# A change to a kernel

A Trainium2 kernel in Tile. Each change is traced through the code before it is run; then its result is given, and at the end why.

## The inputs

From the reference program:

~~~python
D_MODEL = 1024
BATCH = 1
SEQ = 512
DEPTH = 1
DEC_BATCH = 1
DEC_SEQ = 512
PAST_LEN = 128
MIX_WIDTH = D_MODEL
ATTN_HEAD_DIM = 64
ATTN_WIDTH = MIX_WIDTH // 2
ATTN_HEADS = ATTN_WIDTH // ATTN_HEAD_DIM
ATTN_KV_HEADS = 2
ATTN_GROUP = ATTN_HEADS // ATTN_KV_HEADS
KV_WIDTH = ATTN_KV_HEADS * ATTN_HEAD_DIM
WINDOW = 128
BLOCK = 128
RET_WIDTH = MIX_WIDTH - ATTN_WIDTH
RET_HEAD_DIM = 128
RET_HEADS = RET_WIDTH // RET_HEAD_DIM
RET_CHUNK = 128
D_FF = 4 * D_MODEL
N_MOD = 6
EPS = 1e-6
NEG_INF = -1e30
IN_SIZES = (ATTN_WIDTH, KV_WIDTH, KV_WIDTH, RET_WIDTH, RET_WIDTH, RET_WIDTH, RET_WIDTH)
IN_WIDTH = sum(IN_SIZES)
IN_OFFSETS = tuple(int(o) for o in np.cumsum(IN_SIZES)[:-1])
kernel_name = "hymba_swa_retention_adaln_encoder"
_drawn_inputs = setup_inputs
def setup_inputs(seed: int = 0) -> dict:
    key = jax.random.key(seed)
    ks = jax.random.split(key, 16)
    f32 = jnp.float32
    base_decay = jnp.log(jnp.exp2(5.0 + jnp.arange(RET_HEADS, dtype=f32)) - 1.0)
    return {
        "x_prompt": jax.random.normal(ks[0], (BATCH, SEQ, D_MODEL), f32),
        "x_sample": jax.random.normal(ks[1], (DEC_BATCH, DEC_SEQ, D_MODEL), f32),
        "c_prompt": jax.random.normal(ks[2], (BATCH, D_MODEL), f32),
        "c_sample": jax.random.normal(ks[3], (DEC_BATCH, D_MODEL), f32),
        "w_ada": jax.random.normal(ks[4], (DEPTH, D_MODEL, N_MOD * D_MODEL), f32) * 0.02,
        "b_ada": jax.random.normal(ks[5], (DEPTH, N_MOD * D_MODEL), f32) * 0.01,
        "norm1_g": 1.0 + 0.02 * jax.random.normal(ks[6], (DEPTH, D_MODEL), f32),
        "w_in": jax.random.normal(ks[7], (DEPTH, D_MODEL, IN_WIDTH), f32) * D_MODEL ** -0.5,
        "attn_sink": 0.5 * jax.random.normal(ks[8], (DEPTH, ATTN_HEADS), f32),
        "ret_decay_fwd": base_decay[None] + 0.1 * jax.random.normal(ks[9], (DEPTH, RET_HEADS), f32),
        "ret_decay_bwd": base_decay[None] + 0.1 * jax.random.normal(ks[10], (DEPTH, RET_HEADS), f32),
        "w_out": jax.random.normal(ks[11], (DEPTH, MIX_WIDTH, D_MODEL), f32) * MIX_WIDTH ** -0.5,
        "norm2_g": 1.0 + 0.02 * jax.random.normal(ks[12], (DEPTH, D_MODEL), f32),
        "w_mlp1": jax.random.normal(ks[13], (DEPTH, D_MODEL, D_FF), f32) * D_MODEL ** -0.5,
        "w_mlp2": jax.random.normal(ks[14], (DEPTH, D_FF, D_MODEL), f32) * D_FF ** -0.5,
        "final_g": 1.0 + 0.02 * jax.random.normal(ks[15], (D_MODEL,), f32),
    }
def setup_inputs(seed=0):
    import zlib
    import numpy as np
    out = dict(_drawn_inputs(seed))
    spreads = {}
    factors = {'b_ada': 3.116, 'norm1_g': 6.945, 'attn_sink': 8.0, 'norm2_g': 4.995, 'final_g': 2.829}
    for name, (base, spread) in spreads.items():
        noise = np.random.default_rng([zlib.crc32(name.encode()), seed]).standard_normal(out[name].shape)
        drawn = base * np.exp(spread * noise) if base else spread * noise
        out[name] = __import__('jax').numpy.asarray(drawn.astype(out[name].dtype))
    for name, factor in factors.items():
        out[name] = (out[name] * factor).astype(out[name].dtype)
    return out
~~~

## The kernel

This version passes the check below. Parts that the changes do not touch are left out, as marked.

~~~python
import math
from contextlib import ExitStack
import concourse.bass as bass
import concourse.tile as tile
from concourse import mybir
from concourse.masks import make_identity
from concourse._compat import with_exitstack
F32 = mybir.dt.float32
F32R = mybir.dt.float32r
BF16 = mybir.dt.bfloat16
AF = mybir.ActivationFunctionType
ALU = mybir.AluOpType
P = 128
NB = 2
S = 512
D = 1024
KC = D // P
NT = S // P
EPS = 1e-6
FF = 4096
AH, AHD = 8, 64
RH, RHD = 4, 128
MASKED = 1e34
N_R4 = 32
@with_exitstack
def trunk_kernel(ctx, tc, x0, x1, c0, c1, w_ada, b_ada, norm1_g, w_in, attn_sink, decay_f, decay_b,
# ... lines 27 to 32 left out
    const = ctx.enter_context(tc.tile_pool(name="const", bufs=1))
    front = ExitStack()
    work = front.enter_context(tc.tile_pool(name="work", bufs=1))
    banks_open = ExitStack()
    psum = banks_open.enter_context(tc.tile_pool(name="psum", bufs=1, space=bass.MemoryType.PSUM))
    mixer = ExitStack()
    mwork = mixer.enter_context(tc.tile_pool(name="mwork", bufs=1))
    x2s = tc.dram_tile((NB * S, D), F32, name="x2s")
    gates = tc.dram_tile((2 * NB, D), F32, name="gates")
    def mm_bank(name):
        return psum.tile([P, 512], F32, tag="mm", name=name, bufs=3)
    def aux_bank(name):
        return psum.tile([P, 512], F32, tag="aux", name=name, bufs=5)
    def r4(name, dtype=F32R):
        return work.tile([P, 2, 512], dtype, tag="r4", name=name, bufs=N_R4)
    def r4f(name):
        return r4(name, F32).rearrange("p a n -> p (a n)")
    def f2(name, dtype=F32):
        return work.tile([P, 512], dtype, tag="f2", name=name, bufs=8)
    def junk(name):
        return work.tile([P, 1024], BF16, tag="f2", name=name, bufs=8)
    def small(shape, name, tag="small", bufs=24):
        return work.tile(shape, F32, tag=tag, name=name, bufs=bufs)
    def f(ap):
        return ap.bitcast(F32)
    spare_ws = object()
    in_order = tc.keep_in_program_order
    def pin(start):
        before = {}
        for i in list(nc.cur_bb.bb.instructions)[start:]:
            if i.engine in before:
                tc.add_manual_dep(i, before[i.engine].name, mybir.DependencyInfo(
                    mybir.DependencyClass.NoSync, mybir.DependencyReason.DATA), reason="order")
            before[i.engine] = i
    def raw_unit(src, name, spare=False):
        t = r4f(f"raw_{name}") if spare else work.tile([P, 1024], F32, tag="raw", name=f"raw_{name}", bufs=3)
        n = src.shape[1] * src.shape[2]
        nc.sync.dma_start(t[:, :n].rearrange("p (a n) -> p a n", n=src.shape[2]), src)
        return t
    def split_high(t, name, pool=None):
        if pool is spare_ws:
            w = [r4(f"w{s}_{name}").rearrange("p a n -> p (a n)") for s in "hl"]
        else:
            w = [(pool or work).tile([P, 1024], F32R, tag="ws", name=f"w{s}_{name}", bufs=4) for s in "hl"]
        nc.scalar.copy(w[0], t)
        return w
    def split_unit(src, name, lo_engine, pool=None):
        t = raw_unit(src, name)
        w = split_high(t, name, pool)
        lo_engine.tensor_sub(w[1], t, f(w[0]))
        return [x.rearrange("p (a n) -> p a n", n=src.shape[2]) for x in w]
    kept = {}
    def keep_unit(key, w):
        d = kept[key] = tc.dram_tile((P, 2, 1024), F32, name=f"kept_{key}")
        for s in range(2):
            nc.sync.dma_start(d[:, s, :], f(w[s]).rearrange("p a n -> p (a n)"))
    def kept_unit(key, name, n, lows=None):
        w = []
        for s in range(2):
            pool, tag, bufs = ((work, "ws", 4), lows or (work, "raw", 3))[s]
            t = pool.tile([P, 1024], F32R, tag=tag, name=f"w{'hl'[s]}_{name}", bufs=bufs)
            nc.sync.dma_start(f(t), kept[key][:, s, :])
            w.append(t.rearrange("p (a n) -> p a n", n=n))
        return w
    def cols_unit(wt, k0, nk, col, n):
        return wt[k0 * P:(k0 + nk) * P, col:col + n].rearrange("(k p) n -> p k n", p=P)
    def mm3(ps, lhs, rhs, start, stop):
        nc.tensor.matmul(ps, lhs[0], rhs[0], start=start, stop=False)
        nc.tensor.matmul(ps, lhs[0], rhs[1], start=False, stop=False)
        nc.tensor.matmul(ps, lhs[1], rhs[0], start=False, stop=stop)
    ident = const.tile([P, P], F32, name="ident")
    make_identity(nc, ident)
    ones_r = const.tile([P, P], F32R, name="ones_r")
    ones_f = f2("ones_f")
    nc.vector.memset(ones_f[:, :P], 1.0)
    nc.vector.tensor_copy(ones_r, ones_f[:, :P])
    pairing = const.tile([4, 2], F32, name="pairing")
    nc.vector.tensor_tensor(pairing, ident[:4, 0:2], ident[:4, 2:4], ALU.add)
    neghalf = const.tile([P, 4], F32, name="neghalf")
    nc.vector.memset(neghalf, -0.5)
    def load_x_tile(b, t):
        xt = r4f(f"x_{b}_{t}")
        in_order(nc.sync.dma_start(xt, xin[b][t * P:(t + 1) * P, :]))
        return xt
    xt0 = [load_x_tile(0, t) for t in range(2)]
    rows = const.tile([80, P], F32, name="rows")
    for r0, src in ((0, c0[0]), (8, c1[0]), (16, norm1_g[0]), (24, norm2_g[0]), (32, b_ada)):
        n = src.shape[0] // P
        in_order(nc.sync.dma_start(rows[r0:r0 + n, :], src.rearrange("(r p) -> r p", p=P)))
    dec = const.tile([P, 2, RH], F32, name="dec")
    nc.gpsimd.dma_start(dec[:, 0, :], decay_f.broadcast_to([P, RH]))
    nc.gpsimd.dma_start(dec[:, 1, :], decay_b.broadcast_to([P, RH]))
    sink = const.tile([P, AH], F32, name="sink")
    nc.gpsimd.dma_start(sink, attn_sink.broadcast_to([P, AH]))
    cols = const.tile([P, 80], F32, name="cols")
    gcol = (cols[:, 16:24], cols[:, 24:32])
    bcol = cols[:, 32:80]
    cact = const.tile([P, KC, NB], F32, name="cact")
    c4 = const.tile([P, KC, 4], F32R, name="c4")
    onep = const.tile([P, KC], F32, name="onep")
    def conditioning():
# ... lines 134 to 136 left out
        th = small([P, 16], "cth")
        nc.scalar.activation(th, cols[:, 0:16], AF.Tanh, scale=0.5)
        yield
        nc.vector.scalar_tensor_tensor(cact.rearrange("p k b -> p b k"), th.rearrange("p (b k) -> p b k", b=NB), 1.0,
                                       cols[:, 0:16].rearrange("p (b k) -> p b k", b=NB), ALU.add, ALU.mult)
        nc.vector.tensor_scalar(cact, cact, 0.5, None, ALU.mult)
        yield
        nc.vector.tensor_scalar(onep, bcol[:, KC:2 * KC], 1.0, None, ALU.add)
        nc.vector.tensor_copy(c4[:, :, 0:2], cact)
        nc.vector.tensor_sub(c4[:, :, 2:4], cact, f(c4[:, :, 0:2]))
        yield
    mod_a = [const.tile([P, KC, NB], F32, name=f"mod_a{i}") for i in range(2)]
    mod_s = [const.tile([P, KC, NB], F32, name=f"mod_s{i}") for i in range(2)]
    def finish_mod(which, is_scale, k0, nk, m):
        base = (which * 3 + (1 if is_scale else 0)) * KC
        for b in range(NB):
            bc = bcol[:, base + k0:base + k0 + nk]
            if is_scale:
                dst = mod_a[which][:, k0:k0 + nk, b]
                nc.vector.scalar_tensor_tensor(dst, m[b], 1.0, bc, ALU.add, ALU.add)
                nc.vector.tensor_tensor(dst, dst, gcol[which][:, k0:k0 + nk], ALU.mult)
            else:
                nc.vector.tensor_tensor(mod_s[which][:, k0:k0 + nk, b], m[b], bc, ALU.add)
    def first_mod(is_scale, kc, m):
        if is_scale:
            nc.vector.tensor_scalar(mod_a[0][:, kc, :], m, onep[:, kc:kc + 1], gcol[0][:, kc:kc + 1], ALU.add, ALU.mult)
        else:
            nc.vector.tensor_scalar(mod_s[0][:, kc, :], m, bcol[:, kc:kc + 1], None, ALU.add)
    def ada_sums(name, ws, done, stops=(), paired=False):
        split = isinstance(ws[0], list)
        m = 4 if split else NB
        pm = aux_bank(f"pm_{name}")
        out = pm[:m, :256].rearrange("p (c n) -> p c n", c=2)
        for kk in range(KC):
            kh, k = divmod(kk, 4)
            sides = [(c4, w) for w in ws[kh]] if split else [(cact, ws[kh].rearrange("p (c k n) -> p c k n", c=2, n=P))]
            for s, (c_, w) in enumerate(sides):
                nc.tensor.matmul(out, c_[:, kk, :], w[:, :, k, :], start=(kk == 0 and s == 0),
                                 stop=(kk == KC - 1 and s == len(sides) - 1))
            if kk in stops:
                yield
        mr = small([4, 256], f"mr_{name}", tag="mr", bufs=2)
        nc.scalar.copy(mr[:m, :], pm[:m, :256])
        yield
        pt = aux_bank(f"pmt_{name}")
        for c in range(2):
            mc = mr[:m, c * P:(c + 1) * P]
            if paired:
                nc.tensor.matmul(pt[:, c * 2:c * 2 + 2], mc, pairing, start=True, stop=True)
            else:
                nc.tensor.transpose(pt[:, c * m:c * m + m], mc, ident[:m, :m])
        if split and not paired:
            m4 = small([P, 2, 4], f"m4_{name}")
            nc.vector.tensor_copy(m4.rearrange("p c s -> p (c s)"), pt[:, 0:8])
            ms = small([P, 2, 2], f"ms_{name}")
            nc.vector.tensor_tensor(ms, m4[:, :, 0:2], m4[:, :, 2:4], ALU.add)
        else:
            ms = pt[:, 0:4].rearrange("p (c b) -> p c b", c=2)
        for c in range(2):
            done(c, ms[:, c, :])
        yield
    def ada_partial(col, name, acc):
        for b in range(NB):
            acc.append(f2(f"adacc_{name}_{b}"))
        for kq in range(4):
            t = raw_unit(cols_unit(w_ada, kq * 2, 2, col, 512), f"ada2_{name}_{kq}")
            for k in range(2):
                kk = kq * 2 + k
                for b in range(NB):
                    src = t[:, k * 512:(k + 1) * 512]
                    cb = cact[:, kk, b:b + 1]
                    if kk == 0:
                        nc.scalar.activation(acc[b], src, AF.Copy, scale=cb)
                    elif b == 0:
                        nc.vector.scalar_tensor_tensor(acc[b], src, cb, acc[b], ALU.mult, ALU.add)
                    else:
                        pr = f2(f"adap_{name}_{kk}")
                        nc.scalar.activation(pr, src, AF.Copy, scale=cb)
                        nc.gpsimd.tensor_tensor(acc[b], acc[b], pr, ALU.add)
            yield
    def ada_columns(which, is_scale):
        base = which * 3 + (1 if is_scale else 0)
        for cg in range(2):
            acc = []
            yield from ada_partial(base * D + cg * 512, f"c{base}_{cg}", acc)
            yield
            m = []
            for b in range(NB):
                pt = aux_bank(f"pact_{base}_{cg}_{b}")
                for c in range(4):
                    nc.tensor.transpose(pt[:, c * P:(c + 1) * P], acc[b][:, c * P:(c + 1) * P], ident)
                mt = small([P, 4], f"mt_{base}_{cg}_{b}")
                nc.vector.tensor_reduce(mt, pt.rearrange("p (c q) -> p c q", q=P), mybir.AxisListType.X, ALU.add)
                m.append(mt)
            finish_mod(which, is_scale, cg * 4, 4, m)
    def ada_gate(which):
        base = which * 3 + 2
        for cg in range(2):
            cs = slice(cg * 512, (cg + 1) * 512)
            acc = []
            yield from ada_partial(base * D + cg * 512, f"g{base}_{cg}", acc)
            br = f2(f"br_{base}_{cg}")
            nc.sync.dma_start(br[0:1, :], b_ada[base * D + cg * 512:base * D + (cg + 1) * 512].rearrange("(o d) -> o d", o=1))
            sps = []
            for b in range(NB):
                nc.vector.tensor_tensor(acc[b][0:1, :], acc[b][0:1, :], br[0:1, :], ALU.add)
                sp = [f2(f"adsp_{base}_{cg}_{b}_{i}", F32R) for i in range(2)]
                nc.scalar.copy(sp[0], acc[b])
                nc.vector.tensor_sub(sp[1], acc[b], f(sp[0]))
                sps.append(sp)
            yield
            for b in range(NB):
                sp = sps[b]
                pg = aux_bank(f"pg_{base}_{cg}_{b}")
                nc.tensor.matmul(pg[0:2, :], ones_r[:, 0:2], sp[0], start=True, stop=False)
                nc.tensor.matmul(pg[0:2, :], ones_r[:, 0:2], sp[1], start=False, stop=True)
                nc.scalar.copy(acc[b][0:1, :], pg[0:1, :])
                nc.gpsimd.dma_start(gates[which * NB + b:which * NB + b + 1, cs], acc[b][0:1, :])
    def gate_row(which, b, cs):
        g_ = f2(f"gate_{which}_{b}_{cs.start}")
        n = cs.stop - cs.start
        tc.keep_in_program_order(
            nc.sync.dma_start(g_, gates[which * NB + b:which * NB + b + 1, cs].broadcast_to([P, n])))
        return g_
    def rms_rstd(ssq, name, engine=nc.vector):
        v = small([P, 1], f"rv_{name}")
        engine.tensor_scalar(v, ssq, 1.0 / D, EPS, ALU.mult, ALU.add)
        r = small([P, 1], f"rr_{name}")
        nc.gpsimd.tensor_tensor(r, v, neghalf[:, 0:1], ALU.pow)
        return r
    def transposed(tiles, kc, name):
        pt = aux_bank(name)
        for t in range(NT):
            nc.tensor.transpose(pt[:, t * P:(t + 1) * P], tiles[t][:, kc * P:(kc + 1) * P], ident)
        return pt
    def x_rstd(b, t, xt):
        ssq = small([P, 1], f"ssq_{b}_{t}")
        nc.scalar.activation(junk(f"jk_{b}_{t}"), xt, AF.Square, accum_out=ssq)
        return rms_rstd(ssq, f"x_{b}_{t}")
    def x_scale(xt, r):
        nc.vector.tensor_scalar(xt, xt, r, None, ALU.mult)
    def modulated(which, b, kc, src):
        dst = r4(f"h_{which}_{b}_{kc}")
        t = f2(f"hm_{which}_{b}_{kc}")
        nc.vector.tensor_scalar(t, src, mod_a[which][:, kc, b:b + 1], mod_s[which][:, kc, b:b + 1], ALU.mult, ALU.add)
        nc.scalar.copy(dst[:, 0, :], t)
        (nc.vector if kc % 2 == 0 or which == b == 0 else nc.gpsimd).tensor_sub(dst[:, 1, :], t, f(dst[:, 0, :]))
        return dst
    def split2(ps_, name):
        d = r4(name)
        nc.scalar.copy(d[:, 0, :], ps_)
        nc.vector.tensor_sub(d[:, 1, :], ps_, f(d[:, 0, :]))
        return d
    def take_k(b, bank):
        ks = []
        for g in range(2):
            k_ = r4(f"ks_{b}_{g}")
            own, oth = slice(g * 64, g * 64 + 64), slice(64 - g * 64, 128 - g * 64)
            src = bank[own, :]
            nc.scalar.copy(k_[own, 0, :], src)
            nc.scalar.copy(k_[oth, 0, :], src)
            nc.vector.tensor_sub(k_[own, 1, :], src, f(k_[own, 0, :]))
            nc.vector.tensor_sub(k_[oth, 1, :], src, f(k_[own, 0, :]))
            ks.append(k_)
        return ks
    def copied(bank, name):
        vt = f2(f"vt_{name}")
        nc.scalar.copy(vt, bank)
        return vt
    def natural(vt, name):
        pv = aux_bank(f"pvt_{name}")
        for t in range(NT):
            nc.tensor.transpose(pv[:, t * P:(t + 1) * P], vt[:, t * P:(t + 1) * P], ident)
        return pv
    def take_v(b, vt):
        pv = natural(vt, f"a{b}").rearrange("p (t g e) -> p t g e", t=NT, g=2)
        va = r4(f"va_{b}").rearrange("p a n -> p (a n)").rearrange("p (t g s e) -> p t g s e", t=NT, g=2, s=2)
        nc.scalar.copy(va[:, :, :, 0, :], pv)
        nc.vector.tensor_sub(va[:, :, :, 1, :], pv, f(va[:, :, :, 0, :]))
        return va
    def take_q(b, c, bank):
        q2 = r4(f"qs_{b}_{c}")
        for e in range(2):
            own, oth = slice(e * 64, e * 64 + 64), slice(64 - e * 64, 128 - e * 64)
            nc.scalar.copy(q2[own, e, :], bank[own, :])
            nc.vector.tensor_sub(q2[oth, e, :], bank[own, :], f(q2[own, e, :]))
        return [q2[:, 0, :], q2[:, 1, :]]
    def take_gate(name, bank):
        g_ = f2(f"rg_{name}")
        nc.scalar.activation(g_, bank, AF.Tanh, scale=0.5)
        nc.vector.scalar_tensor_tensor(g_, g_, 1.0, bank, ALU.add, ALU.mult)
        return g_
    def attn_block(b, g, i, qs, k_, a, mix):
# ... lines 330 to 335 left out
        st = [mwork.tile([P, 384], F32, tag="st", name=f"st_{nm}_{hh}", bufs=8) for hh in range(4)]
# ... lines 337 to 349 left out
        for hh in range(4):
            nc.scalar.activation(st[hh][:, :w], st[hh][:, :w], AF.Exp, bias=negm[:, hh:hh + 1], scale=0.125,
                                 accum_out=den[:, hh:hh + 1])
        nc.scalar.activation(es, es, AF.Exp)
# ... lines 354 to 356 left out
        for hh in range(4):
            if hh % 2 == 0:
                nc.scalar.activation(st[hh][:, :w], st[hh][:, :w], AF.Copy, scale=rden[:, hh:hh + 1])
            else:
                nc.vector.tensor_scalar(st[hh][:, :w], st[hh][:, :w], rden[:, hh:hh + 1], None, ALU.mult)
        yield 2
        pts = []
        for jj in range(nj):
            pt = aux_bank(f"ppt_{nm}_{jj}")
            for hh in range(4):
                nc.tensor.transpose(pt[:, hh * P:(hh + 1) * P], st[hh][:, jj * P:(jj + 1) * P], ident)
            pts.append(split2(pt, f"pt_{nm}_{jj}"))
        yield 1
        va = a["v"]
        po = aux_bank(f"po_{nm}")
        for jj in range(nj):
            for s in range(2):
                nc.tensor.matmul(po, va[:, j0 + jj, g].rearrange("p s e -> p (s e)"), pts[jj][:, s, :],
                                 start=(jj == 0 and s == 0), stop=(jj == nj - 1 and s == 1))
        tmp = f2(f"otmp_{nm}")
        nc.scalar.copy(tmp[0:64, :], po[64:128, :])
        of = mix[g][:, :, isl]
# ... lines 379 to 382 left out
    def ret_head(b, h, q_, k_, v_, sg, mix):
        nm = f"{b}_{h}"
        dtab = decay_table(b, h)
        py = aux_bank(f"py_{nm}")
        sc = [None] * NT
        def scores(sb):
            ssl = slice(sb * P, (sb + 1) * P)
            psc = aux_bank(f"prs_{nm}_{sb}")
            mm3(psc, (k_[:, 0, ssl], k_[:, 1, ssl]), (q_[:, 0, :], q_[:, 1, :]), True, True)
            sf = f2(f"rsf_{nm}_{sb}")
            o = 384 - sb * P
            nc.vector.scalar_tensor_tensor(sf, psc, RHD ** -0.5, dtab[:, o:o + 512], ALU.mult, ALU.mult)
            sc[sb] = r4(f"rsc_{nm}_{sb}")
            nc.scalar.copy(sc[sb][:, 0, :], sf)
            nc.vector.tensor_sub(sc[sb][:, 1, :], sf, f(sc[sb][:, 0, :]))
        def values(sb):
            hsl = slice(h * P, (h + 1) * P)
            mm3(py, (v_[sb][:, 0, hsl], v_[sb][:, 1, hsl]), (sc[sb][:, 0, :], sc[sb][:, 1, :]), sb == 0, sb == NT - 1)
# ... lines 401 to 404 left out
        for sb in range(NT):
# ... lines 406 to 408 left out
            if sb < NT - 1:
                yield 1
        yt = f2(f"ryt_{nm}")
        nc.scalar.copy(yt, py)
        yield 1
# ... lines 414 to 423 left out
        rs = small([P, NT], f"rrs_{nm}")
        nc.gpsimd.tensor_tensor(rs, va, neghalf[:, :NT], ALU.pow)
        yn = f2(f"ryn_{nm}")
        for t in range(NT):
            nc.vector.tensor_scalar(yn[:, t * P:(t + 1) * P], pn[:, t * P:(t + 1) * P], mv[:, t, 0:1],
# ... lines 429 to 434 left out
    sink8 = const.tile([P, AH], F32, name="sink8")
    TW = 896
    dl = mwork.tile([P, TW], F32, name="dl")
    nc.gpsimd.iota(dl, pattern=[[1, TW]], base=-384, channel_multiplier=-1, allow_small_or_imprecise_dtypes=True)
    bias_t = mwork.tile([P, AH, 384], BF16, name="bias_t")
    def masked_distance():
        nc.vector.tensor_scalar(sink8, sink, 8.0, None, ALU.mult)
        di = r4f("di")
        da, dm = di[:, :384], di[:, 384:768]
        nc.vector.scalar_tensor_tensor(da, dl[:, 256:640], -1.0, dl[:, 256:640], ALU.mult, ALU.max)
        nc.vector.tensor_scalar(dm, da, 128.5, MASKED, ALU.is_gt, ALU.mult)
        nc.vector.tensor_tensor(da, da, dm, ALU.add)
        return da
    def bias_tables(da):
        for h in range(AH):
            nc.scalar.activation(bias_t[:, h, :], da, AF.Copy, scale=-8.0 * 2.0 ** -(h + 1))
            yield
    lg = const.tile([P, 2, RH], F32, name="lg")
    nlb = const.tile([P, RH], F32, name="nlb")
    def log_decays():
# ... lines 455 to 457 left out
        z = small([P, 8], "lg_z")
        nc.scalar.activation(z, ax, AF.Exp, scale=-1.0)
        yield
        z2 = small([P, 8], "lg_z2")
# ... lines 462 to 482 left out
    def decay_table(b, h):
        if b == 1:
            dt = mwork.tile([P, TW], F32, tag="dtab", name=f"dtab_{b}_{h}", bufs=2)
# ... lines 486 to 488 left out
        dt = mwork.tile([P, TW], F32, tag="dtab", name=f"dtab_{b}_{h}", bufs=2)
# ... lines 490 to 494 left out
        return dt
    background, stages, active, extra, later = [], [], [], [], []
    clock = [0, 0.0]
    def tick_background():
        while background:
            if next(background[0], "end") != "end":
                return
            background.pop(0)
    def tick_stage(force=False):
        while stages and len(active) < 2:
            kind, start = stages.pop(0)
            active.append([start(), 0, kind])
        for a in active:
            if a[1] <= clock[0] or force:
# ... lines 509 to 515 left out
    def between(rate):
        clock[0] += 1
        for item in [x for x in later if x[0] <= clock[0]]:
            later.remove(item)
            item[1]()
        if extra:
            if next(extra[0], "end") == "end":
                extra.pop(0)
        clock[1] = min(clock[1] + rate, 3.0)
        while clock[1] >= 1.0 and tick_stage():
            clock[1] -= 1.0
    def flush():
        while later or extra or stages or active:
            clock[0] += 1
            for item in later:
                item[1]()
            later.clear()
            while extra:
                if next(extra[0], "end") == "end":
                    extra.pop(0)
            if stages or active:
                tick_stage(True)
    class Unit:
        def __init__(self, load, use, done=None, keep=None):
            self.load, self.use, self.done, self.keep = load, use, done, keep
    def run_units(units, rate, hooks={}, pace=1.0):
        due = 0.0
        nxt = units[0].load()
        for n, u in enumerate(units):
            cur, nxt = nxt, (units[n + 1].load() if n + 1 < len(units) else None)
            if u.keep is not None:
                u.keep(cur)
            for _ in u.use(cur):
                between(rate)
            due += pace
            if due > 0.999:
                due -= 1.0
                tick_background()
            if n in hooks:
                hooks[n]()
    def proj_unit(hT, col, name, done):
        key = f"in{col}"
        def load():
            if hT is hT_of[1]:
                return kept_unit(key, name, P)
            return split_unit(cols_unit(w_in, 0, KC, col, P), name, nc.gpsimd)
        def use(w):
            bank = mm_bank(f"pj_{name}")
            for k in range(KC):
                mm3(bank, (w[0][:, k, :], w[1][:, k, :]), (hT[k][:, 0, :], hT[k][:, 1, :]), k == 0, k == KC - 1)
                if k == 3:
                    yield
            done(bank)
            yield
        return Unit(load, use, done, None if hT is hT_of[1] else lambda w: keep_unit(key, w))
    mixes = [[], []]
    att = [{}, {}]
    def attn_ready(b, g):
        a = att[b]
        for i in range(NT):
            stages.append(("attention", lambda i=i: attn_block(b, g, i, a["q"][2 * g] + a["q"][2 * g + 1], a["k"][g], a, mixes[b])))
    def attn_units(hT, b):
        a = att[b]
        a["q"] = []
        def dk(bank):
            a["k"] = take_k(b, bank)
        def dv(bank):
            vt = copied(bank, f"a{b}")
            def go():
                a["v"] = take_v(b, vt)
            later.append((clock[0] + 1, go))
            mixes[b].extend(r4(f"mix_{b}_{i}", F32) for i in range(2))
        def dq(bank):
            a["q"].append(take_q(b, len(a["q"]), bank))
            if len(a["q"]) % 2 == 0:
                attn_ready(b, len(a["q"]) // 2 - 1)
        return ([proj_unit(hT, 512, f"k{b}", dk), proj_unit(hT, 640, f"v{b}", dv)]
                + [proj_unit(hT, c * P, f"q{b}_{c}", dq) for c in range(4)])
    ret_v = [[], []]
    hT_of = [[], []]
    def ret_v_units(hT, b):
        banks = []
        def unit(kq):
            key = f"rv{kq}"
            def load():
                if b == 1:
                    return kept_unit(key, f"rv{b}_{kq}", 512)
                return split_unit(cols_unit(w_in, kq * 2, 2, 1792, 512), f"rv{b}_{kq}", nc.gpsimd)
            def use(w):
                if kq == 0:
                    banks.extend((mm_bank if t < 3 else aux_bank)(f"pj_rv{b}_{t}") for t in range(NT))
                for t in range(NT):
                    tsl = slice(t * P, (t + 1) * P)
                    for k in range(2):
                        kk = kq * 2 + k
                        mm3(banks[t], (hT[kk][:, 0, tsl], hT[kk][:, 1, tsl]), (w[0][:, k, :], w[1][:, k, :]),
                            kk == 0, kk == KC - 1)
                    if kq == 3:
                        ret_v[b].append(split2(banks[t], f"rv_{b}_{t}"))
                    if t == 1:
                        yield
                yield
            return Unit(load, use, None, (lambda w: keep_unit(key, w)) if b == 0 else None)
        return [unit(kq) for kq in range(4)]
    def ret_units(hT, b, h):
        r = {}
        nm = f"{b}_{h}"
        def dq(bank):
            r["q"] = split2(bank, f"rq_{nm}")
        def dk(bank):
            r["k"] = split2(bank, f"rk_{nm}")
        def dg(bank):
            sg = take_gate(nm, bank)
            if h % 2 == 0:
                mixes[b].append(r4(f"mix_{b}_{2 + h // 2}", F32))
            stages.append(("retention", lambda: ret_head(b, h, r["q"], r["k"], ret_v[b], sg, mixes[b])))
        return [proj_unit(hT, 768 + h * P, f"rq{nm}", dq),
                proj_unit(hT, 1280 + h * P, f"rk{nm}", dk), proj_unit(hT, 2304 + h * P, f"rg{nm}", dg)]
    def out_units(b, late=None):
        mix = mixes[b]
        x2 = [None] * NT
        def x2_tile(t):
            if b == 0:
                return r4f(f"x2_{b}_{t}")
            return late.tile([P, 2, 512], F32, tag="lx", name=f"x2_{b}_{t}", bufs=4).rearrange("p a n -> p (a n)")
        ss = [small([P, 2], f"ss2_{b}_{t}", tag="ss2", bufs=8) for t in range(NT)]
        banks, gr, halves = {}, {}, {}
        def unit(hf, kq):
            hs = slice(hf * 512, (hf + 1) * 512)
            key = f"wo{hf}_{kq}"
            def load():
                if b == 1:
                    w = kept_unit(key, f"wo{b}_{hf}_{kq}", 512, (late, "ws2", 3))
                else:
                    w = split_unit(cols_unit(w_out, kq * 2, 2, hf * 512, 512), f"wo{b}_{hf}_{kq}", nc.gpsimd)
                if hf == 0:
                    ms = halves[kq] = []
                    for k in range(2):
                        m_ = r4(f"ms_{b}_{kq}_{k}")
                        nc.scalar.copy(m_[:, 0, :], mix[kq][:, k, :])
                        nc.vector.tensor_sub(m_[:, 1, :], mix[kq][:, k, :], f(m_[:, 0, :]))
                        ms.append(m_)
                if kq == 2:
                    gr[hf] = gate_row(0, b, hs)
                return w, halves[kq]
            def use(wm):
# ... lines 662 to 664 left out
                for t in range(NT):
                    tsl = slice(t * P, (t + 1) * P)
                    for k in range(2):
                        kk = kq * 2 + k
                        mm3(banks[hf][t], (ms[k][:, 0, tsl], ms[k][:, 1, tsl]), (w[0][:, k, :], w[1][:, k, :]),
                            kk == 0, kk == KC - 1)
                    if t == 1:
                        yield
                if kq == 3:
                    for t in range(NT):
                        if hf == 0:
                            x2[t] = x2_tile(t)
                            tc.keep_in_program_order(nc.sync.dma_start(x2[t], xin[b][t * P:(t + 1) * P, :]))
                        g_ = f2(f"go_{b}_{hf}_{t}")
                        nc.vector.tensor_tensor(g_, banks[hf][t], gr[hf], ALU.mult)
                        nc.vector.tensor_tensor(x2[t][:, hs], x2[t][:, hs], g_, ALU.add)
                    def squares():
                        for t in range(NT):
                            nc.scalar.activation(junk(f"jk2_{b}_{hf}_{t}")[:, :512], x2[t][:, hs], AF.Square,
                                                 accum_out=ss[t][:, hf:hf + 1])
                    if hf == 0:
                        later.append((clock[0] + 2, squares))
                    else:
                        halves["squares"] = squares
                yield
            return Unit(load, use, None, (lambda wm: keep_unit(key, wm[0])) if b == 0 else None)
        def norm2():
            halves["squares"]()
# ... lines 693 to 702 left out
            for kc in range(KC):
                if kc % 2 == 0:
                    hr.append(r4(f"hr_{b}_{kc // 2}", F32))
                pt = transposed(x2, kc, f"px2_{b}_{kc}")
                dst, a_, s_ = hr[kc // 2][:, kc % 2, :], mod_a[1][:, kc, b:b + 1], mod_s[1][:, kc, b:b + 1]
                if kc % 2 == 0:
                    nc.scalar.activation(dst, pt, AF.Identity, bias=s_, scale=a_)
                else:
                    nc.vector.tensor_scalar(dst, pt, a_, s_, ALU.mult, ALU.add)
# ... lines 712 to 715 left out
    NPAIR = FF // P // 2
    GP = 4
# ... lines 718 to 720 left out
    def half(b):
        return slice(0, 512) if b is None else slice(b * 256, (b + 1) * 256)
    def split_to(hi, lo, src):
        nc.scalar.copy(hi, src)
        nc.vector.tensor_sub(lo, src, f(hi))
    def h_combos(b):
        hr, t1 = hraw[b], [None, None]
        blocks = [[hr[2 * k + kp][:, :, j * 256:(j + 1) * 256] for k in range(2) for j in range(2)] for kp in range(2)]
        for p in range(7):
            for kp in range(2):
                b11, b12, b21, b22 = blocks[kp]
                if p == P6:
                    t1[kp] = f2(f"ht1_{b}_{kp}").rearrange("p (k n) -> p k n", k=2)
                    nc.vector.tensor_sub(t1[kp], b12, b11)
                    nc.vector.tensor_sub(b12, b22, b12)
# ... lines 736 to 743 left out
    class FirstPair:
        def __init__(self, n, late):
            self.n, self.late = n, late
            self.raw = []
            for k in range(2):
                t = work.tile([P, 1024], F32, tag="raw", name=f"raw_w1_{n}_{k}", bufs=3).rearrange("p (k n) -> p k n", n=256)
                nc.sync.dma_start(t, cols_unit(w_mlp1, 4 * k, 4, n * 256, 256))
                self.raw.append(t)
            self.left = {}
        def pair(self, name, own):
            pool, tag, bufs = (self.late, "ws2", 3) if own else (work, "ws", 4)
            return pool.tile([P, 1024], F32R, tag=tag, name=f"wc_{self.n}_{name}", bufs=bufs)
        def prep(self, p):
            r1, r2 = self.raw
            c = lambda t: t.rearrange("p (s k n) -> p s k n", s=2, n=P)
            w = lambda t: t.rearrange("p (k n) -> p k n", n=256)
            F1, F2 = slice(0, P), slice(P, 256)
            if p in (P1, P2):
                t = c(self.pair(f"a{p}", True))
                split_to(t[:, 0], t[:, 1], (r1 if p == P1 else r2)[:, :, F1])
                self.left[p] = t[:, 0], t[:, 1]
            elif p == P6:
                self.s1 = f2(f"ws1_{self.n}").rearrange("p (k n) -> p k n", n=P)
                nc.vector.tensor_tensor(self.s1, r1[:, :, F2], r2[:, :, F2], ALU.add)
                nc.vector.tensor_sub(r1[:, :, F2], r1[:, :, F1], r1[:, :, F2])
# ... lines 769 to 772 left out
                self.left[P7] = h[:, :, F2], l[:, :, F2]
            elif p == P5:
                t = c(self.pair("s1", True))
                split_to(t[:, 0], t[:, 1], self.s1)
                self.left[P5] = t[:, 0], t[:, 1]
            elif p == P4:
                nc.vector.tensor_sub(r2[:, :, F1], r2[:, :, F1], r1[:, :, F1])
                h, l = w(self.pair("s4h", False)), w(self.pair("s4l", False))
# ... lines 781 to 783 left out
        def room(self):
            n = self.n
            if n == 0:
                self.c = [f2(f"u_{n}_{i}") for i in range(4)]
            else:
                two = [self.four(f"u_{n}_{i}") for i in range(2)]
                self.c = [two[i // 2][:, i % 2, :] for i in range(4)]
        def four(self, name):
            if self.n % 2 == 0:
                return r4(name, F32)
            return self.late.tile([P, 2, 512], F32, tag="lx", name=name, bufs=4)
        def use(self, p, b=None):
# ... lines 796 to 810 left out
            src = bank[:, cs]
            relu2 = lambda t: nc.vector.scalar_tensor_tensor(t, t, 0.0, t, ALU.max, ALU.mult)
            if p == P1:
                nc.scalar.copy(c11, src)
            elif p == P2:
                nc.vector.tensor_tensor(c11, src, c11, ALU.add)
                relu2(c11)
            elif p == P6:
                nc.scalar.copy(c21, src)
            elif p == P7:
                nc.scalar.copy(c22, src)
            elif p == P5:
                nc.vector.tensor_tensor(c22, src, c22, ALU.add)
                relu2(c22)
            elif p == P4:
                nc.vector.tensor_tensor(c21, src, c21, ALU.add)
                relu2(c21)
# ... lines 828 to 830 left out
        def store(self):
            c11, c12, c21, c22 = self.c
            two = [self.four(f"s_{self.n}_{i}") for i in range(2)]
            s1, s2, s3, s4 = [two[i // 2][:, i % 2, :] for i in range(4)]
            nc.vector.tensor_tensor(s1, c12, c22, ALU.add)
            nc.vector.tensor_sub(s2, s1, c11)
            nc.vector.tensor_sub(s3, c11, c12)
            nc.vector.tensor_sub(s4, c21, s2)
            g, i = divmod(self.n, GP)
            for p, t in ((P1, c11), (P2, c21), (P4, c22), (P5, s1), (P6, s2), (P7, s3), (P3, s4)):
                nc.sync.dma_start(spill[g][p, :, i, :], t)
    xt0 += [load_x_tile(0, t) for t in range(2, NT)]
    wi, pairs = {}, {}
    def load_wi(kc):
        wi[kc] = raw_unit(cols_unit(w_in, kc, 1, 0, 768), f"wi_{kc}", spare=kc < 2)
    def load_one(kc):
        one = []
        for kh in range(2):
            t = r4f(f"raw_ada1_{kc}_{kh}")
            for s in range(2):
                in_order(nc.sync.dma_start(t[:, s * 512:(s + 1) * 512].rearrange("p (k n) -> p k n", n=P),
                                           cols_unit(w_ada, kh * 4, 4, s * D + kc * P, P)))
            one.append(t)
        return one
    def load_pair(kc):
        for s in (1, 0):
            for kh in range(2):
                pairs[kc, s, kh] = raw_unit(cols_unit(w_ada, kh * 4, 4, s * D + kc * P, 256), f"ada1_{kc}_{s}_{kh}", True)
    def high_pair(kc, s):
        for kh in range(2):
            t = pairs[kc, s, kh]
            pairs[kc, s, kh] = t, split_high(t, f"ada1_{kc}_{s}_{kh}", spare_ws if s == 0 else None)
    def low_pair(kc, s, kh, engine):
        t, w = pairs[kc, s, kh]
        engine.tensor_sub(w[1], t, f(w[0]))
        pairs[kc, s, kh] = [x.rearrange("p (k c n) -> p c k n", k=4, c=2) for x in w]
    def high_one(kc, kh):
        ones[kc][kh] = ones[kc][kh], split_high(ones[kc][kh], f"ada1_{kc}_{kh}", spare_ws)
    def low_one(kc, kh, engine):
        t, w = ones[kc][kh]
        engine.tensor_sub(w[1], t, f(w[0]))
        ones[kc][kh] = [x.rearrange("p (c k n) -> p c k n", c=2, n=P) for x in w]
    def one(kc, **kw):
        return ada_sums(f"{kc}", ones[kc], lambda c, m: first_mod(c == 1, kc, m), **kw)
    def pair(kc, s):
        return ada_sums(f"{kc}_{s}", [pairs[kc, s, kh] for kh in range(2)], lambda c, m: first_mod(s == 1, kc + c, m))
    def split_wi(kc, engine=nc.vector, low=nc.gpsimd):
        w = [r4(f"wi{s}_{kc}").rearrange("p a n -> p (a n)")[:, :768] for s in "hl"]
        if engine is nc.scalar:
            nc.scalar.copy(w[0], wi[kc][:, :768])
        else:
            nc.vector.tensor_copy(w[0], wi[kc][:, :768])
        low.tensor_sub(w[1], wi[kc][:, :768], f(w[0]))
        wi[kc] = w
    def take_xT(kc, pt):
        if kc % 2 == 0:
            pair = r4(f"xT_{kc}", F32)
            xT.extend([pair[:, 0, :], pair[:, 1, :]])
        if kc % 2 == 0:
            nc.scalar.copy(xT[kc], pt)
        else:
            nc.vector.tensor_copy(xT[kc], pt)
    def prepare(kc):
        hT[0].append(modulated(0, 0, kc, xT[kc]))
    def products(kc, c0, c1):
        w, h_ = wi[kc], hT[0][kc]
        for c in range(c0, c1):
            cs = slice(order[c] * P, (order[c] + 1) * P)
            mm3(open_banks[c], (w[0][:, cs], w[1][:, cs]), (h_[:, 0, :], h_[:, 1, :]), kc == 0, kc == KC - 1)
        if c1 == 6:
            for k in ([] if kc == 0 else [kc - 1] if kc < KC - 1 else [kc - 1, kc]):
                for s in range(2):
                    nc.scalar.dma_start(kept_first[:, :, s, k * P:(k + 1) * P],
                                        f(wi[k][s]).rearrange("p (c n) -> p c n", n=P))
# ... lines 905 to 909 left out
    for kc in range(2):
        ones.append(load_one(kc))
        load_wi(kc)
    load_pair(2)
# ... lines 914 to 917 left out
    def x_columns(t):
        for kc in range(6):
            nc.tensor.transpose(banks[kc][:, t * P:(t + 1) * P], xt0[t][:, kc * P:(kc + 1) * P], ident)
# ... lines 921 to 955 left out
    low_pair(2, 1, 0, nc.vector)
    low_pair(2, 1, 1, nc.gpsimd)
    first = attn_units(hT[0], 0)
    open_banks = [(mm_bank if c < 3 else aux_bank)(f"first_{c}") for c in range(6)]
# ... lines 960 to 968 left out
    low_pair(2, 0, 0, nc.vector)
    low_pair(2, 0, 1, nc.gpsimd)
    products(0, 2, 6)
    split_wi(2)
# ... lines 973 to 978 left out
    next(g)
    high_pair(4, 1)
    g = pair(2, 0)
    next(g)
    products(1, 1, 2)
    next(g)
    next(tables)
    prepare(2)
    low_pair(4, 1, 0, nc.vector)
    low_pair(4, 1, 1, nc.gpsimd)
    split_wi(3)
    prepare(3)
    products(1, 2, 6)
    logs = log_decays()
    for kc in range(4, KC, 2):
        high_pair(kc, 0)
        low_pair(kc, 0, 0, nc.vector)
        if kc > 4:
            next(logs)
        low_pair(kc, 0, 1, nc.gpsimd)
        products(kc - 2, 0, 3)
        g = pair(kc, 1)
        next(g)
        products(kc - 2, 3, 5)
        next(g)
        next(tables)
        split_wi(kc)
        if kc > 4:
            next(logs)
        products(kc - 2, 5, 6)
        g = pair(kc, 0)
        next(g)
        if kc + 2 < KC:
            load_pair(kc + 2)
            load_wi(kc + 2)
            load_wi(kc + 3)
            high_pair(kc + 2, 1)
        products(kc - 1, 0, 1)
        next(g)
        next(tables)
        prepare(kc)
        next(logs)
        if kc + 2 < KC:
            low_pair(kc + 2, 1, 0, nc.vector)
            low_pair(kc + 2, 1, 1, nc.gpsimd)
        split_wi(kc + 1, low=nc.gpsimd if kc == 4 else nc.vector)
        next(logs)
        prepare(kc + 1)
        next(logs)
        next(tables)
        products(kc - 1, 1, 6)
    next(tables)
    pin(start)
    products(KC - 2, 0, 6)
    for c in range(6):
        products(KC - 1, c, c + 1)
        first[c].done(open_banks[c])
    def norm_x1():
        xt = [load_x_tile(1, t) for t in range(NT)]
        for t in range(NT):
            x_scale(xt[t], x_rstd(1, t, xt[t]))
        yield
        yield
        for kc in range(KC):
            hT[1].append(modulated(0, 1, kc, transposed(xt, kc, f"px_1_{kc}")))
            yield
    background.extend([ada_gate(0), ada_columns(1, True), ada_columns(1, False)])
    units = ret_v_units(hT[0], 0)
    for h in range(RH):
        units += ret_units(hT[0], 0, h)
    run_units(units, 1.3, {9: lambda: extra.append(norm_x1())})
    units = attn_units(hT[1], 1) + ret_v_units(hT[1], 1)
    for h in range(RH):
        units += ret_units(hT[1], 1, h)
    run_units(units, 1.3, pace=0.7)
    units, norm2_0 = out_units(0)
    run_units(units, 1.0)
    flush()
    while background:
        tick_background()
    mixer.close()
    lates = ExitStack()
    late = lates.enter_context(tc.tile_pool(name="late", bufs=1))
    units, norm2_1 = out_units(1, late)
    pairs_1 = []
    def norm2_0_all():
        yield from norm2_0()
        for i, _ in enumerate(h_combos(0)):
            if i % 3 == 2:
                yield
        for p in (P1, P6):
            pairs_1[0].prep(p)
            yield
    def first_weights():
        pairs_1.append(FirstPair(0, late))
    extra.append(norm2_0_all())
    run_units(units, 0, {1: first_weights})
    while extra:
        if next(extra[0], "end") == "end":
            extra.pop(0)
    flush()
    pair = pairs_1[0]
    pair.room()
    for p in (P2, P5, P4):
        pair.prep(p)
    prep = norm2_1()
    for p in range(7):
        pair.use(p, 0)
        if p == P1:
            next(prep)
    with tc.issue_after(pair.last.ins):
        for _ in prep:
            pass
    combos = h_combos(1)
    nxt = FirstPair(1, late)
    background.append(ada_gate(1))
    for p in range(7):
        next(combos)
        next(combos)
        pair.use(p, 1)
        nxt.prep(p)
    pair.store()
    ng = NPAIR // GP
    raw_w, raw_u, left, right, t1 = {}, {}, {}, {}, {}
    acc, fin = {}, {}
    ends = {}
    def lx(name, dtype=F32):
        return late.tile([P, 2, 512], dtype, tag="lx", name=name, bufs=4)
    def load_w(g, k, j):
        for h in range(2):
            t = raw_w[g, k, j, h] = r4(f"w2_{g}_{k}{j}_{h}", F32)
            n0 = g * GP + 2 * h
            nc.sync.dma_start(t, w_mlp2.rearrange("(n k p) c -> p n k c", k=2, p=P)[:, n0:n0 + 2, k, j * 512:(j + 1) * 512])
    def load_u(g, p):
        for h in range(2):
            t = raw_u[g, p, h] = (r4 if g == 0 and p in (P1, P2) else lx)(f"ur_{g}_{p}_{h}", F32)
            in_order(nc.sync.dma_start(t, spill[g][p][:, 2 * h:2 * h + 2, :]))
    def split_pairs(name, src):
        hi, lo = r4(f"{name}h"), r4(f"{name}l")
        split_to(hi, lo, src)
        return hi, lo
    def prep(g, p):
        for h in range(2):
            b11, b12, b21, b22 = [raw_w.get((g, k, j, h)) for k in range(2) for j in range(2)]
            if p == P6:
# ... lines 1124 to 1133 left out
    def multiply(g, p, t):
# ... lines 1135 to 1137 left out
        if first and ti == 0:
            bank[own, th] = bps.tile([P, 2, 512], F32, tag=f"{own}{th}", name=f"{own}_{g}_{p}_{th}", bufs=1)
# ... lines 1140 to 1149 left out
    def gather(p, th, src):
        q = where[p]
        if (q, th) not in acc:
            tag, pool, bufs = homes[q]
            acc[q, th] = pool.tile([P, 2, 512], F32, tag=tag, name=f"acc_{q[0]}{q[1]}_{th}", bufs=bufs)
            nc.scalar.copy(acc[q, th], src)
        else:
            nc.vector.tensor_tensor(acc[q, th], src, acc[q, th], ALU.add)
    def cols_of(j):
        return slice(j * 512, (j + 1) * 512)
    def final_loads():
        for j in range(2):
            for b in range(NB):
                fin["g", b, j] = f2(f"fgate_{b}_{j}")
                in_order(nc.sync.dma_start(fin["g", b, j], gates[NB + b:NB + b + 1, cols_of(j)].broadcast_to([P, 512])))
            fin["f", j] = f2(f"fgain_{j}")
            in_order(nc.sync.dma_start(fin["f", j], final_g[cols_of(j)].rearrange("(o d) -> o d", o=1).broadcast_to([P, 512])))
    def final_rows(i):
        for t in range(4):
            r0 = (t // 2) * S + i * 256 + (t % 2) * P
            fin["x", i, t] = r4f(f"x2r_{i}_{t}")
            in_order(nc.sync.dma_start(fin["x", i, t], x2s[r0:r0 + P, :]))
    def gated_sums(q):
        for t in range(4):
            a = acc[q, t // 2][:, t % 2, :]
            x = fin["x", q[0], t][:, cols_of(q[1])]
            nc.vector.tensor_tensor(a, a, fin["g", t // 2, q[1]], ALU.mult)
            nc.vector.tensor_tensor(x, x, a, ALU.add)
    def gated_bank(q, t, src):
        a = acc[q, t // 2][:, t % 2, :]
        x = fin["x", q[0], t][:, cols_of(q[1])]
        nc.vector.tensor_tensor(a, src, fin["g", t // 2, q[1]], ALU.mult)
        nc.vector.tensor_tensor(x, x, a, ALU.add)
    def squares(q, t):
        i, j = q
        ss = small([P, 1], f"ssf_{i}_{t}_{j}")
        nc.scalar.activation(junk(f"jkf_{i}_{t}_{j}")[:, :512], fin["x", i, t][:, cols_of(j)], AF.Square, accum_out=ss)
        before = fin.get(("ms", i, t), EPS)
        ms = fin["ms", i, t] = small([P, 1], f"msf_{i}_{t}_{j}")
        nc.gpsimd.tensor_scalar(ms, ss, 1.0 / D, before, ALU.mult, ALU.add)
    def finish(i, t):
        r = small([P, 1], f"rf_{i}_{t}")
        nc.gpsimd.tensor_tensor(r, fin["ms", i, t], neghalf[:, 0:1], ALU.pow)
        x = fin["x", i, t]
        r0 = i * 256 + (t % 2) * P
        for j in range(2):
            nc.vector.scalar_tensor_tensor(x[:, cols_of(j)], x[:, cols_of(j)], r, fin["f", j], ALU.mult, ALU.mult)
            nc.sync.dma_start(yout[t // 2][r0:r0 + P, cols_of(j)], x[:, cols_of(j)])
    ahead = {P1: lambda: (load_w(0, 0, 0), load_u(0, P1)),
             P2: lambda: prep(0, P1),
             P6: lambda: (load_w(0, 1, 0), load_u(0, P2)),
             P5: lambda: prep(0, P2),
             P4: lambda: load_w(0, 0, 1),
             P3: lambda: load_w(0, 1, 1)}
    for n in range(1, NPAIR):
        pair, nxt = nxt, (FirstPair(n + 1, late) if n + 1 < NPAIR else None)
        pair.room()
        for p in range(7):
            pair.use(p)
            if nxt is not None:
                nxt.prep(p)
            elif p in ahead:
                ahead[p]()
        pair.store()
# ... lines 1214 to 1218 left out
    bps = ctx.enter_context(tc.tile_pool(name="bps", bufs=1, space=bass.MemoryType.PSUM, reuse_waits="tile"))
# ... lines 1220 to 1222 left out
    def loads(s):
        if 2 < s < len(steps):
            load_u(*steps[s])
    def weights(s):
        if 2 < s < len(steps):
            g, p = steps[s]
            for k, j in blocks.get(p, ()):
                load_w(g, k, j)
    for s, (g, p) in enumerate(steps[:-2]):
# ... lines 1232 to 1238 left out
        for t in range(4):
            src = multiply(g, p, t)
            if final and p == P4:
                gated_bank((1, 0), t, src[:, t % 2, :])
                squares((1, 0), t)
            elif t % 2 == 1:
                gather(p, t // 2, src)
        if final:
            if p == P2:
                final_rows(1)
                final_rows(0)
            elif p == P6:
                gated_sums((1, 0))
                gated_sums((0, 0))
            elif p == P7:
                gated_sums((1, 1))
                gated_sums((0, 1))
# ... lines 1256 to 1260 left out
        src = multiply(g, p, t)
# ... lines 1262 to 1267 left out
_INS = ['x_prompt', 'x_sample', 'c_prompt', 'c_sample', 'w_ada', 'b_ada', 'norm1_g', 'w_in', 'attn_sink',
        'ret_decay_fwd', 'ret_decay_bwd', 'w_out', 'norm2_g', 'w_mlp1', 'w_mlp2', 'final_g']
_OUTS = [((1, 512, 1024), 'float32'), ((1, 512, 1024), 'float32')]
def kernel(**inputs):
# ... lines 1272 to 1278 left out
    for name in _INS:
        a = _np.ascontiguousarray(inputs[name])
        arrays[f"in_{name}_dram"] = a
        args.append(nc.dram_tensor(f"in_{name}_dram", a.shape, _mybir.dt.from_np(a.dtype), kind="ExternalInput").ap())
    for i, (shape, dtype) in enumerate(_OUTS):
        dt = _mybir.dt.from_np(_np.dtype(dtype))
        args.append(nc.dram_tensor(f"out_{i}_dram", shape, dt, kind="ExternalOutput").ap())
# ... lines 1286 to 1290 left out
~~~

## The check

Each version is built for the chip and then run in the instruction-level simulator with its race detector on. The run must end, and the outputs must be finite and agree with the reference within bounds. A version can fail by a data race, a semaphore race, a deadlock, NaN or inf, wrong values, a read of memory that it has not written, or a refusal by the build. The simulator fills memory that was never written with NaN and refuses most reads of bytes that still belong to an earlier tile. Tile gives a tile its slot at its first write; tiles of one tag take their slots in the order in which the code first writes them, while other ready work may be reordered; a deadlock over slots is found when the kernel is built.

## Change 1, to the kernel above

~~~diff
--- before.py
+++ after.py
@@ -207,12 +207,8 @@
                     cb = cact[:, kk, b:b + 1]
                     if kk == 0:
                         nc.scalar.activation(acc[b], src, AF.Copy, scale=cb)
-                    elif b == 0:
+                    else:
                         nc.vector.scalar_tensor_tensor(acc[b], src, cb, acc[b], ALU.mult, ALU.add)
-                    else:
-                        pr = f2(f"adap_{name}_{kk}")
-                        nc.scalar.activation(pr, src, AF.Copy, scale=cb)
-                        nc.gpsimd.tensor_tensor(acc[b], acc[b], pr, ALU.add)
             yield
     def ada_columns(which, is_scale):
         base = which * 3 + (1 if is_scale else 0)
@@ -1046,11 +1042,11 @@
     units = ret_v_units(hT[0], 0)
     for h in range(RH):
         units += ret_units(hT[0], 0, h)
-    run_units(units, 1.3, {9: lambda: extra.append(norm_x1())})
+    run_units(units, 1.3, {9: lambda: extra.append(norm_x1())}, pace=0.5)
     units = attn_units(hT[1], 1) + ret_v_units(hT[1], 1)
     for h in range(RH):
         units += ret_units(hT[1], 1, h)
-    run_units(units, 1.3, pace=0.7)
+    run_units(units, 1.3)
     units, norm2_0 = out_units(0)
     run_units(units, 1.0)
     flush()
~~~

### Trace

1. The diff, hunk by hunk.
 - `ada_partial`: for `kk > 0` both `b` now run `nc.vector.scalar_tensor_tensor(acc[b], src, cb, acc[b], ALU.mult, ALU.add)`. The `pr` tile (tag `f2`, bufs 8), its scalar copy and the gpsimd add go.
 - First mixer run: `pace` goes from 1.0 to 0.5.
 - Second mixer run: `pace` goes from 0.7 to 1.0. Both move the background work, which touches tags `raw`, `f2`, `aux`, `small` and the DRAM tile `gates`.

2. Operands of the new vector op. `src` is `t[:, k*512:(k+1)*512]`, F32 [128,512] in SBUF; `acc[b]` has the same shape; `cb` is `cact[:, kk, b:b+1]`, [128,1] F32. All start at partition 0, so two SBUF tensor inputs share a quadrant. The `b == 0` branch used exactly this form. Legal.

3. Who writes before the read? At `kk == 0` the scalar engine writes `acc[b]` for both `b`. Seven updates `kk = 1..7` follow on vector. The in-place read and write cover the same elements in the same order, and the op has no 2-port mode. The Trainium skill's "VectorE: DVE Perf Modes" says that program order alone does not make a same-engine read-after-write safe; Tile tracks each access to `acc[b]` and places the waits, the removed gpsimd waits included.

4. Values. Before, batch 1 had `acc + src*c1` through `pr`; now it is one multiply-add. Both compute in fp32, so only rounding moves. Closed.

5. Count of background ticks. `ada_gate(0)` per `cg` has four partial yields and one after the splits: 10 yields, ending at tick 11. Each `ada_columns` has 10 yields, so the list empties at tick 31. First run: 4 + 12 = 16 units. With 0.5, `due` reaches 1.0 > 0.999 at units 1, 3, ..., 15: 8 ticks. Second run: 6 + 4 + 12 = 22 units, 22 ticks. Total 30. Before: 16 + 15 = 31.

6. Could a consumer be written ahead of its producer? `gate_row(0, 0, ...)` first occurs in `out_units(0)` at `kq == 2`; both halves of gate 0 are stored by tick 11, at second-run unit 2. Tick 31 falls in `out_units(0)`, unit 0. `mod_a[1]` and `mod_s[1]` are read in `norm2_0`, behind `while background: tick_background()`. Closed by that loop.

7. Tag `raw`, 3 slots, second run. `kept_unit` puts the low half of each next unit in `raw`; at a tick the next unit holds one, and `raw_unit` takes one that is consumed by its own two `k` trips before the yield. A tick per unit still needs at most one new slot beside the prefetched one. Closed.

8. Tag `f2`, 8 slots. The peak is across the gate's middle yield: `acc` 2 plus `sp` 4 = 6, held until the `pg` matmuls and copies of the next tick. `br` is free after the second add. Before, the second such window opened after first-run unit 9 and closed after unit 10; `sg` of heads 0 and 1 may be pending then, 6 + 2 = 8. Now the first window opens at tick 5, unit 9, and closes at unit 11; the next `sg` comes at unit 12, after the close. `norm_x1` adds `junk` at unit 10 and `hm` tiles in unit 11. Can they block the release? `pg` needs only `sp` and an `aux` bank, and ready work may pass a blocked first write. A few `px` or `po` banks could wait on `f2` slots, out of 5 `aux`. Tight, not shown to close a cycle.

9. The second window: tick 10 at second-run unit 1, tick 11 at unit 2. By then `sg` of all four heads has been created; `vt` of the value unit is consumed by `go` in the same unit's `between`. If three or more heads were unfinished, 2 + 4 + 3 = 9 exceeds 8, and the fourth `sp` would wait on a head whose `sf` comes later in the tag. Up to there about 36 `between` calls at 1.3 give about 46 stage ticks for 8 attention blocks and the heads. How many advances a tick makes stands in left-out lines of `tick_stage`. With about four advances per block, two heads at most remain. This stays an open risk of D.

10. The attention blocks of batch 1 start after second-run unit 3, past that window. Later ticks hold only the two `acc` tiles, and no `pr` joins them, so the pressure there falls. The last `ada_columns` tail takes two `aux` banks in turn, each released by its `tensor_reduce`.

11. Weighing. Arithmetic, operands and order of producers close. The riskiest new access is the first write of the second half's `sp` tiles in `f2`, now beside the pending gates of the later heads; the printed lines show 6 + 2 slots under a moderate stage rate and no certain cycle. A slot deadlock is the only fault in view, possible rather than certain. A pass is the forecast.

Verdict before the run: it passes the check (chance of passing: 62 in 100).

### Result

The version deadlocked.

~~~text
DeadlockException: Deadlock detected!
Tile dtab_0_2_2292 (needed by I-2294, InstTensorScalarPtr from kernel.py::487) is waiting for a slot of tag 'dtab' of pool 'mwork' (bufs=2); all of that tag's slots are held by dtab_0_0_1739, dtab_0_1_1901.
Tile jk_1_0_1869 (needed by I-1870, InstActivation from kernel.py::270) is waiting for a slot of tag 'f2' of pool 'work' (bufs=8); all of that tag's slots are held by adacc_g2_0_0_1054, adacc_g2_0_1_1055, adsp_2_0_0_0_1829, adsp_2_0_0_1_1830, adsp_2_0_1_0_1834, adsp_2_0_1_1_1835, rg_0_0_1508, rg_0_1_1805.
Tile pj_rq0_3_2142 (needed by I-2143, InstMatmult from kernel.py::100) is waiting for a slot of tag 'mm' of pool 'psum' (bufs=3); all of that tag's slots are held by pj_rg0_2_2052, pj_rk0_2_1953, pj_rq0_2_1847.
Tile wh_rg0_3_2228 (needed by I-2230, InstTensorCopy from kernel.py::77) is waiting for a slot of tag 'ws' of pool 'work' (bufs=4); all of that tag's slots are held by wh_rk0_3_2135, wh_rq0_3_2045, wl_rk0_3_2136, wl_rq0_3_2046.
Tile raw_ada2_g2_1_2_2375 (needed by I-2376, InstDMACopy from kernel.py::70) is waiting for a slot of tag 'raw' of pool 'work' (bufs=3); all of that tag's slots are held by raw_ada2_g2_1_0_2037, raw_ada2_g2_1_1_2220, raw_rg0_3_2226.
If the tiles on a line above must be live at the same time, raise bufs= for their tag or give some of them another tag.
  line 1282, in kernel: with _tile.TileContext(nc) as tc:
~~~

## Trying a fix

The `f2` line shows `jk_1_0` waiting while two `adacc`, four `adsp`, `rg_0_0` and `rg_0_1` hold all 8 slots. With `pace=0.5`, tick 5 creates the `adsp` tiles after unit 9; their `pg` matmuls come only at tick 6, after unit 11. `norm_x1` writes `jk_1_0` in unit 10 and `px_1_0` in unit 11. Thus `pg` stands behind `px_1_0` in tag `aux`, `px_1_0` needs `jk_1_0` through `x_scale`, and `jk_1_0` needs an `adsp` slot. Step 8 wrongly let `pg` pass. At pace 1.0, the second half's `pg` followed unit 10, before `px_1_0`. A repair must write `pg` before `norm_x1` can intervene. Consuming each batch's split inside its own trip does this in both halves and also lowers the peak, which merely moving the pace would not.

~~~diff
--- before.py
+++ after.py
@@ -234,5 +234,4 @@
             br = f2(f"br_{base}_{cg}")
             nc.sync.dma_start(br[0:1, :], b_ada[base * D + cg * 512:base * D + (cg + 1) * 512].rearrange("(o d) -> o d", o=1))
-            sps = []
             for b in range(NB):
                 nc.vector.tensor_tensor(acc[b][0:1, :], acc[b][0:1, :], br[0:1, :], ALU.add)
@@ -240,8 +239,4 @@
                 nc.scalar.copy(sp[0], acc[b])
                 nc.vector.tensor_sub(sp[1], acc[b], f(sp[0]))
-                sps.append(sp)
-            yield
-            for b in range(NB):
-                sp = sps[b]
                 pg = aux_bank(f"pg_{base}_{cg}_{b}")
                 nc.tensor.matmul(pg[0:2, :], ones_r[:, 0:2], sp[0], start=True, stop=False)
~~~

Each `sp` pair is now consumed before the next, with no yield between, so `jk_1_0` cannot split producer from consumer. The tail needs two `acc`, two `sp` and briefly `br`; three pending `rg` tiles still fit in 8. The gate ends at tick 9, second-run unit 0, and all background work at tick 29 of 30. The remaining risks are retention temporaries in `f2` at that earlier tick and a second slot cycle hidden by the first; the lower peak makes both less likely. Chance of passing: 82 in 100.

The patched version passed the check.

The run confirms that consuming each `sp` pair in its own trip removes the slot cycle; the patched version was not run on a chip. The patch cures the fault and keeps both hunks of the change. It gives up spreading the gate's tail over two ticks, in `ada_gate(1)` too. Passing `10:` instead of `9:` to `run_units` would also write `pg` before `px_1_0`; that was not run. The effect in the second half was not tested alone. The "must" above is too strong: with `10:`, `norm_x1` would still write `jk_1_0` inside the window, and only `px_1_0` would come after `pg`. The count of three pending `rg` tiles rests on left-out lines of `ret_head` and `tick_stage`.

## Why change 1 failed

First writes within a tag keep code order, by the ordering rule stated with the check, so a free `aux` bank does not let `pg` pass a `px` bank that waits. The message names the full `f2` slots, not this `aux` link, which rests on that rule and the code. Before the change, the tick that wrote the second half's `pg` came ahead of the first `px` bank.

On a chip. The build stops while the instructions are being ordered, so no program exists and nothing reaches a chip.

The trace in hindsight. Step 8 went wrong. It placed the window correctly (units 9 to 11) and saw `junk` at unit 10, but gave no sum for the new timing, in which `rg_0_0` and `rg_0_1`, made at units 6 and 9, fill the last two slots. It then relied on "`pg` needs only `sp` and an `aux` bank, and ready work may pass a blocked first write", which assumes that passing is allowed within a tag. Walking the two bare `yield`s of `norm_x1` against the units shows two `px` banks claimed before the first half's `pg`. "Closes at unit 11" hid that the tick comes after that unit's `use`.

Step 11 named the wrong place: the second-half window of step 9. The patched version holds no `sp` pair across a yield, and the failing run never showed that window. The `raw` line of the message belongs to the first run, which step 7 did not treat: `raw_ada2_g2_1_0` and `_1` are held, likely because the second half's `acc` tiles queue behind `jk_1_0`. The tick count in step 5 holds for the version that it traced; the patch takes two yields out of `ada_gate(0)`.

To carry over. When a change moves the pace of interleaved generators, list for each yield that holds tiles the first writes that now fall before its release, in every tag the release needs, and check that none of them depends on a tile waiting for the held slots.
